# A change to a kernel

A Trainium2 kernel in Tile. Each change is traced through the code before it is run; then its result is given, and at the end why.

## The inputs

From the reference program:

~~~python
D_MODEL = 1024
BATCH = 1
SEQ = 512
DEPTH = 2
N_EVEN = (DEPTH + 1) // 2
N_ODD = DEPTH // 2
A_CHUNK = 128
A_GROUPS = 4
A_WIDTH = D_MODEL // 2
A_GROUP_DIM = A_WIDTH // A_GROUPS
B_HEADS = 8
B_NOPE = 64
B_ROPE = 32
B_VDIM = 64
B_Q_RANK = 384
B_KV_RANK = 256
B_BLOCK = 128
B_WIDTH = B_HEADS * B_VDIM
ROPE_THETA = 10000.0
EVEN_IN = 2 * A_WIDTH + B_Q_RANK + B_KV_RANK + B_ROPE
C_HEADS = 4
C_DK = D_MODEL // 2 // C_HEADS
C_DV = D_MODEL // C_HEADS
C_GATE_RANK = 16
C_GATE_TAU = 16.0
C_CHUNK = 64
ODD_IN = 2 * C_HEADS * C_DK + 2 * C_HEADS * C_DV + C_GATE_RANK
D_FF = 4 * D_MODEL
ALPHA = (2.0 * DEPTH) ** 0.25
BETA = (8.0 * DEPTH) ** -0.25
LN_EPS = 1e-5
kernel_name = "hybrid_gmlp_mla_gla_deepnorm"
_drawn_inputs = setup_inputs
def setup_inputs(seed: int = 0) -> dict:
    key = jax.random.key(seed)
    ks = jax.random.split(key, 26)
    def nrm(k, shape, scale):
        return jax.random.normal(k, shape, jnp.float32) * scale
    def gain(k, shape):
        return 1.0 + nrm(k, shape, 0.02)
    d = D_MODEL
    return {
        "x": nrm(ks[0], (BATCH, SEQ, d), 1.0),
        "positions": jnp.broadcast_to(jnp.arange(SEQ, dtype=jnp.int32), (BATCH, SEQ)),
        "ln1_g": gain(ks[1], (DEPTH, d)),
        "ln1_b": nrm(ks[2], (DEPTH, d), 0.02),
        "ln2_g": gain(ks[3], (DEPTH, d)),
        "ln2_b": nrm(ks[4], (DEPTH, d), 0.02),
        "w_in_even": nrm(ks[5], (N_EVEN, d, EVEN_IN), d ** -0.5),
        "a_w_s": nrm(ks[6], (N_EVEN, A_GROUPS, A_CHUNK, A_CHUNK), A_CHUNK ** -0.5),
        "a_b_s": 1.0 + nrm(ks[7], (N_EVEN, A_GROUPS, A_CHUNK), 0.1),
        "a_ln_g": gain(ks[8], (N_EVEN, A_GROUPS, A_GROUP_DIM)),
        "a_ln_b": nrm(ks[9], (N_EVEN, A_GROUPS, A_GROUP_DIM), 0.02),
        "b_q_norm": gain(ks[10], (N_EVEN, B_Q_RANK)),
        "b_kv_norm": gain(ks[11], (N_EVEN, B_KV_RANK)),
        "b_w_uq": nrm(ks[12], (N_EVEN, B_Q_RANK, B_HEADS * (B_NOPE + B_ROPE)), B_Q_RANK ** -0.5),
        "b_w_ukv": nrm(ks[13], (N_EVEN, B_KV_RANK, B_HEADS * (B_NOPE + B_VDIM)), B_KV_RANK ** -0.5),
        "w_out_even": nrm(ks[14], (N_EVEN, A_WIDTH + B_WIDTH, d), BETA * (A_WIDTH + B_WIDTH) ** -0.5),
        "w_in_odd": nrm(ks[15], (N_ODD, d, ODD_IN), d ** -0.5),
        "c_w_gate": nrm(ks[16], (N_ODD, C_GATE_RANK, C_HEADS * C_DK), C_GATE_RANK ** -0.5),
        "c_b_gate": nrm(ks[17], (N_ODD, C_HEADS * C_DK), 0.1),
        "c_ln_g": gain(ks[18], (N_ODD, C_DV)),
        "c_ln_b": nrm(ks[19], (N_ODD, C_DV), 0.02),
        "w_out_odd": nrm(ks[20], (N_ODD, C_HEADS * C_DV, d), BETA * (C_HEADS * C_DV) ** -0.5),
        "w_ff1": nrm(ks[21], (DEPTH, d, D_FF), d ** -0.5),
        "w_ff2": nrm(ks[22], (DEPTH, D_FF, d), BETA * D_FF ** -0.5),
    }
def setup_inputs(seed=0):
    import zlib
    import numpy as np
    out = dict(_drawn_inputs(seed))
    spreads = {}
    factors = {'a_b_s': 3.214,
     'a_ln_g': 34.892,
     'a_ln_b': 31.459,
     'b_q_norm': 8.0,
     'b_kv_norm': 8.0,
     'c_b_gate': 6.236,
     'c_ln_g': 26.301,
     'c_ln_b': 25.96}
    for name, (base, spread) in spreads.items():
        noise = np.random.default_rng([zlib.crc32(name.encode()), seed]).standard_normal(out[name].shape)
        drawn = base * np.exp(spread * noise) if base else spread * noise
        out[name] = __import__('jax').numpy.asarray(drawn.astype(out[name].dtype))
    for name, factor in factors.items():
        out[name] = (out[name] * factor).astype(out[name].dtype)
    return out
~~~

## The kernel

This version passes the check below. Parts that the changes do not touch are left out, as marked.

~~~python
import itertools
import math
from collections import deque
from contextlib import ExitStack
import numpy as np
import concourse.bass as bass
import concourse.tile as tile
from concourse import mybir
from concourse._compat import with_exitstack
F32 = mybir.dt.float32
F32R = mybir.dt.float32r
I32 = mybir.dt.int32
U8 = mybir.dt.uint8
AF = mybir.ActivationFunctionType
ALU = mybir.AluOpType
P = 128
D = 1024
S = 512
NT = S // P
KD = D // P
DFF = 4 * D
DEPTH = 2
ALPHA = (2.0 * DEPTH) ** 0.25
LN_EPS = 1e-5
A_WIDTH = 512
A_GROUPS = 4
B_HEADS, B_NOPE, B_ROPE, B_VDIM = 8, 64, 32, 64
B_QK = B_NOPE + B_ROPE
B_Q_RANK, B_KV_RANK = 384, 256
ROPE_THETA = 10000.0
HALF = B_ROPE // 2
C_HEADS, C_DK, C_DV = 4, 128, 256
C_GATE_RANK = 16
C_GATE_TAU = 16.0
WIDE, NARROW = (64, 32, 16), (8, 4, 2, 1)
NEG = -1.0e30
MAGIC_RSQRT = float(0x5F3759DF)
MAGIC_ROUND = 1.5 * 2.0**23
WG = 1024
def two_pi_parts():
    rest, parts = 2.0 * math.pi, []
    for _ in range(3):
        e = math.floor(math.log2(rest))
        q = 2.0 ** (e - 7)
        c = math.floor(rest / q) * q
        parts.append(c)
        rest -= c
    return parts + [float(np.float32(rest))]
class Fill:
    def __init__(self):
        self.q = deque()
        self.owed = 0.0
        self.left = 0.0
    def add(self, gen, w):
        self.q.append(gen)
        self.left += w
        return gen
    def _step(self):
        try:
            c = next(self.q[0])
            self.owed -= c
            self.left -= c
        except StopIteration:
            self.q.popleft()
    def run(self, w):
        self.owed = max(self.owed, -2.0) + w
        while self.q and self.owed > 0.0:
            self._step()
    def until(self, gen, w):
        if gen in self.q:
            while gen in self.q:
                self._step()
            self.owed = 0.0
            self.run(w)
    def drain(self):
        while self.q:
            self._step()
        self.owed = self.left = 0.0
@with_exitstack
def trunk(ctx: ExitStack, tc: tile.TileContext, a: dict, out: bass.AP):
    nc = tc.nc
    ctx.enter_context(tc.manual_schedule(engines={mybir.EngineType.PE}))
    const = ctx.enter_context(tc.tile_pool(name="const", bufs=1))
    wp = ctx.enter_context(tc.tile_pool(name="wp", bufs=8))
    sm = ctx.enter_context(tc.tile_pool(name="sm", bufs=6))
    ps = ctx.enter_context(tc.tile_pool(name="ps", bufs=1, space=bass.MemoryType.PSUM))
    XH = const.tile([P, KD, S], F32R, name="XH")
    XL = const.tile([P, KD, S], F32R, name="XL")
    XN = const.tile([P, NT, D], F32, name="XN")
    LG = const.tile([P, D], F32, name="LG")
    LB = const.tile([P, D], F32, name="LB")
    ident = const.tile([P, P], F32, name="ident")
    EPS = const.tile([P, 1], F32, name="EPS")
    nc.vector.memset(EPS, LN_EPS)
    BANKS = {"mm": 3, "sc": 2, "o": 1, "tp": 2}
    cycle = itertools.cycle(["mm", "sc", "mm", "sc", "mm", "o"])
    def bank(name, tag=None):
        tag = tag or next(cycle)
        return ps.tile([P, 512], F32, tag=tag, name=name, bufs=BANKS[tag])
    def granule(src, kb, cols, pool=wp, raw=None):
        n = kb * cols
        if raw is None:
            raw = wp.tile([P, WG], F32, tag="raw", name="raw", bufs=3)
        hi = pool.tile([P, WG], F32R, tag="whi", name="whi")
        lo = pool.tile([P, WG], F32R, tag="wlo", name="wlo")
        nc.sync.dma_start(raw[:, :n].rearrange("p (k c) -> p k c", k=kb), src.rearrange("(k p) c -> p k c", p=P))
        nc.scalar.copy(hi[:, :n], raw[:, :n])
        nc.vector.tensor_tensor(lo[:, :n], raw[:, :n], hi[:, :n].bitcast(F32), ALU.subtract)
        v = lambda x: x[:, :n].rearrange("p (k c) -> p k c", k=kb)
        return v(hi), v(lo)
    def weave(a, b, n):
        live = True
        while live:
            live = False
            for g, m in ((b, 1), (a, n)):
                for _ in range(m):
                    c = next(g, None)
                    if c is None:
                        break
                    live = True
                    yield c
    def granules(w, r0, rows, kb, cols, pool=wp):
        return [granule(w[r:r + kb * P, cols], kb, cols.stop - cols.start, pool) for r in range(r0, r0 + rows, kb * P)]
    def mm3(acc, lh, ll, rh, rl, first, last):
        nc.tensor.matmul(acc, lh, rh, start=first, stop=False)
        nc.tensor.matmul(acc, lh, rl, start=False, stop=False)
        nc.tensor.matmul(acc, ll, rh, start=False, stop=last)
    def split(hi, lo, src):
        nc.scalar.copy(hi, src)
        nc.vector.tensor_tensor(lo, src, hi.bitcast(F32), ALU.subtract)
    def rsqrt_(var, n, eps=LN_EPS):
        v = sm.tile([P, n], F32, tag=f"nv{n}", name="nv")
        w = sm.tile([P, n], F32, tag=f"nw{n}", name="nw")
        y = sm.tile([P, n], F32, tag=f"ny{n}", name="ny")
        t = sm.tile([P, n], F32, tag=f"nt{n}", name="nt")
        nc.vector.tensor_scalar(v, var, eps, None, ALU.add)
        nc.vector.tensor_scalar(w, var, eps, -0.5, ALU.add, ALU.mult)
        nc.vector.tensor_scalar(y.bitcast(I32), v.bitcast(I32), -0.5, MAGIC_RSQRT, ALU.mult, ALU.add)
        for _ in range(3):
            if n == 1:
                nc.vector.tensor_scalar(t, y, y, w, ALU.mult, ALU.mult)
            else:
                nc.vector.tensor_tensor(t, y, y, ALU.mult)
                nc.vector.tensor_tensor(t, t, w, ALU.mult)
            nc.vector.scalar_tensor_tensor(y, t, 1.5, y, ALU.add, ALU.mult)
        return y
    def tb(t):
        return slice(t * P, (t + 1) * P)
    def to_xT(src, k0, nk, t):
        for k in range(0, nk, 4):
            m = min(4, nk - k)
            pt = bank("xt", "tp")
            for j in range(m):
                nc.tensor.transpose(pt[:, j * P:(j + 1) * P], src[:, (k + j) * P:(k + j + 1) * P], ident)
            split(XH[:, k0 + k:k0 + k + m, tb(t)], XL[:, k0 + k:k0 + k + m, tb(t)],
                  pt[:, :m * P].rearrange("p (k c) -> p k c", k=m))
    def load_ln(g, b):
        nc.sync.dma_start(LG, g.partition_broadcast(P))
        nc.sync.dma_start(LB, b.partition_broadcast(P))
    def new_stats():
        return [sm.tile([P, 2, 6], F32, tag="st", name="st", bufs=8) for _ in range(NT)]
    def add_cols(t, cols, acc, first, stats=()):
        x = XN[:, t, cols]
        nc.vector.scalar_tensor_tensor(x, x, ALPHA if first else 1.0, acc, ALU.mult, ALU.add)
        n = (cols.stop - cols.start) // max(1, len(stats))
        for i, st in enumerate(stats):
            nc.vector.bn_stats(st, x[:, i * n:(i + 1) * n])
    def add_half(t, n, acc, first, stats):
        add_cols(t, slice(n * 512, (n + 1) * 512), acc, first, [stats[t][:, n]] if stats else ())
    def ln_block(t, stats):
        x = XN[:, t, :]
        mv = sm.tile([P, 2], F32, tag="mv", name="mv")
        nc.vector.bn_aggr(mv, stats)
        nc.vector.scalar_tensor_tensor(x, x, mv[:, 0:1], LG, ALU.subtract, ALU.mult)
        rs = rsqrt_(mv[:, 1:2], 1)
        nc.vector.scalar_tensor_tensor(x, x, rs, LB, ALU.mult, ALU.add)
    def ln_store(t, stats):
        x = XN[:, t, :]
        mv = sm.tile([P, 2], F32, tag="mv", name="mv")
        nc.vector.bn_aggr(mv, stats)
        ls = sm.tile([P, 8], F32, tag="mv", name="ls")
# ... lines 182 to 184 left out
        for c in (slice(0, 512), slice(512, D)):
            nc.vector.scalar_tensor_tensor(x[:, c], x[:, c], mv[:, 0:1], LG[:, c], ALU.subtract, ALU.mult)
        nc.vector.reciprocal(y, q)
        nc.vector.tensor_scalar(z, y, y, w, ALU.mult, ALU.mult)
        nc.vector.scalar_tensor_tensor(rs, z, 1.5, y, ALU.add, ALU.mult)
        for c in (slice(0, 512), slice(512, D)):
            nc.vector.scalar_tensor_tensor(x[:, c], x[:, c], rs, LB[:, c], ALU.mult, ALU.add)
            nc.sync.dma_start(out[tb(t), c], x[:, c])
    def norms(mm, stats, bt=None):
        for t in range(NT):
            mm(t, 0, 0, KD)
            yield
            mm(t, 1, 0, 6)
            if t > 0:
                (bt or block_T)(t - 1)
            mm(t, 1, 6, KD)
            ln_block(t, stats[t])
            yield
    def block_T(t):
        to_xT(XN[:, t, :], 0, KD, t)
    def act_stat(acc, lh, ll, g, per, ks, last):
        for k in ks:
            wh, wl = g[k // per]
            mm3(acc, lh[k], ll[k], wh[:, k % per], wl[:, k % per], k == 0, k == last)
    def in_order():
        return tc.manual_schedule(engines={mybir.EngineType.DVE})
    def xblk(t):
        return [XH[:, k, tb(t)] for k in range(KD)], [XL[:, k, tb(t)] for k in range(KD)]
    HALF_S, HK_, GF = S // 2, KD // 2, 2 * P
    PRODUCTS = {"P1": ("A11", "B11"), "P2": ("A12", "B21"), "p3": ("s4", "B22"), "p4": ("A22", "t4"),
                "p5": ("s1", "t1"), "p6": ("s2", "t2"), "p7": ("s3", "t3")}
    ff_T = {}
    def ff(layer, hp, fp, xp, out_proj, prefetch):
        w1, w2 = a["w_ff1"][layer], a["w_ff2"][layer]
        NG = DFF // 2 // GF
# ... lines 220 to 224 left out
        ops["A21"] = ops["s1"]
        def operand(n, t, src, which=(0, 1)):
            h, l = (z[:, :, (t % 2) * P:(t % 2 + 1) * P] for z in ops[n])
            src = src.rearrange("p (k c) -> p k c", k=HK_)
            if 0 in which:
                nc.scalar.copy(h, src)
            if 1 in which:
                nc.vector.tensor_tensor(l, src, h.bitcast(F32), ALU.subtract)
        def x_T(t):
            if t < 2:
                xs = [fp.tile([P, S], F32, tag="x", name="xr", bufs=4) for _ in range(2)]
            else:
                if t == 2:
                    kept.append(xp.tile([P, 2, 2, S], F32, tag="xk", name="xr2"))
                xs = [kept[0][:, t - 2, h] for h in range(2)]
            for h in range(2):
                pt = bank("xt", "tp")
                for j in range(HK_):
                    nc.tensor.transpose(pt[:, tb(j)], XN[:, t, (h * HK_ + j) * P:(h * HK_ + j + 1) * P], ident)
                xr[t, h] = xs[h]
                nc.scalar.copy(xs[h], pt)
                operand(f"A{1 + t // 2}{1 + h}", t, xs[h], (0, 1) if t < 2 else (0,))
        def x_lo(t):
            for h in range(2):
                operand(f"A{1 + t // 2}{1 + h}", t, xr[t, h], (1,))
        def x_sums():
            SUMS = (("s1", (2, 1), (2, 0), (2, 0)), ("s3", (0, 0), (2, 0), (0, 0)), ("s2", (0, 0), (2, 1), (2, 1)),
                    ("s4", (2, 1), (0, 1), (0, 1)))
            at = {}
            for n, x, y, to in (SUMS[1], SUMS[0], *SUMS[2:]):
                for t in range(2):
                    i, j, k = (xr[z[0] + t, z[1]] for z in (x, y, to))
                    at[n, t] = k
                    nc.vector.tensor_tensor(k, i, j, ALU.add if n == "s2" else ALU.subtract)
                if n in ("s1", "s4"):
                    yield
            for n in ("s1", "s3", "s2", "s4"):
                if n != "s1":
                    ops[n] = (xp.tile([P, HK_, HALF_S], F32R, tag=n + "h", name="sh"),
                              xp.tile([P, HK_, HALF_S], F32R, tag=n + "l", name="sl"))
# ... lines 265 to 272 left out
        BLOCK = {"B11": (0, 0), "B12": (0, 1), "B22": (1, 1), "B21": (1, 0)}
        SUM = {"t1": ("B11", "B12"), "t3": ("B12", "B22"), "t2": ("t1", "B22"), "t4": ("t2", "B21")}
        def load1(g, n):
            for m in (n,) if g == 0 else {"B11": ("B11", "B12"), "B21": ("B21",), "t1": ("B22",)}.get(n, ()):
                if g == 0 and m != "B22":
                    raw = wp.tile([P, WG], F32, tag="raw", name="raw", bufs=3)
                elif g == 0 or m in ("B11", "B12"):
                    raw = xp.tile([P, WG], F32, tag="cr", name="cr", bufs=2)
                else:
                    if g not in kept2:
                        kept2[g] = xp.tile([P, 2, WG], F32, tag="xk", name="cr2")
                    raw = kept2[g][:, m == "B21"]
                raws[g, m] = raw
                nc.sync.dma_start(raw.rearrange("p (k c) -> p k c", k=HK_), w1v(*BLOCK[m], g))
        def sum1(g, n):
            if n in SUM and (g, n) not in raws:
                x, y = SUM[n]
                raws[g, n] = raws[g, x]
                nc.vector.tensor_tensor(raws[g, n], raws[g, x], raws[g, y], ALU.add)
        def pair(spare=None):
            if spare is not None:
                return [xp.tile([P, WG], F32R, tag=t, name="ws", **({"bufs": 2} if t == "cr" else {})) for t in spare]
            return wp.tile([P, WG], F32R, tag="whi", name="whi"), wp.tile([P, WG], F32R, tag="wlo", name="wlo")
        EARLY = {"B11": ("s2h", "s2l"), "B21": ("s3h", "s3l"), "B12": ("s4h", "s4l")}
        LAST = [("s4h", "s4l"), ("s3h", "s3l"), ("s2h", "s2l"), ("cr", "cr")]
        def terms1(g, n):
            sum1(g, n)
            raw = raws[g, n]
            if (g, n) == (0, "B22"):
                his = [hp.tile([P, HK_, P], F32R, tag="hh", name="wh") for _ in range(2)]
                los = [hp.tile([P, HK_, P], F32R, tag="hl", name="wl") for _ in range(2)]
# ... lines 304 to 310 left out
        def load2(c, n, half):
            r = half * 2048 + c * GF
            raw = wp.tile([P, WG], F32, tag="raw", name="raw", bufs=3)
            nc.sync.dma_start(raw.rearrange("p (k c) -> p k c", k=2),
                              w2[r:r + GF, n * 512:(n + 1) * 512].rearrange("(k p) c -> p k c", p=P))
            raws["w2", c, n, half] = raw
        def terms2(c, n, half):
            raw = raws.pop(("w2", c, n, half))
            hi, lo = pair(LAST[(c - NG + 2) * 2 + half] if c >= NG - 2 and n == 1 else None)
            split(hi, lo, raw)
            v = lambda x: x.rearrange("p (k c) -> p k c", k=2)
            got_w["w2", c, n, half] = v(hi), v(lo)
        hq = {}
        turns = itertools.cycle("xq")
        def scratch(g):
            return fp.tile([P, S], F32, name="r", **({"tag": "x", "bufs": 4} if g and next(turns) == "x" else {"tag": "q"}))
        def relu2(g, i, j, src, into=None):
            hh = hp.tile([P, 2, HALF_S], F32R, tag="hh", name="hh")
            hl = hp.tile([P, 2, HALF_S], F32R, tag="hl", name="hl")
            r = into if into is not None else scratch(g)
            f = lambda z: z.rearrange("p j t -> p (j t)")
            nc.scalar.activation(r, src, AF.Relu)
            nc.scalar.activation(r, r, AF.Square)
            nc.scalar.copy(f(hh), r)
            late.append(lambda: nc.vector.tensor_tensor(f(hl), r, f(hh).bitcast(F32), ALU.subtract))
            hq[g][i, j] = hh, hl
        late = []
        def flush():
            while late:
                late.pop(0)()
        banks, state = {}, {}
        RELEASED = {"P1": "a", "P2": "a", "p3": "c", "p4": "d", "p5": "e", "p6": "b", "p7": "d"}
        def mul(acc, op, w, first):
            xh, xl = ops[op]
            his, los = w
            for j in range(2):
                d = acc[:, j * HALF_S:(j + 1) * HALF_S]
                for k in range(HK_):
                    for i, (l, r) in enumerate(((his[j][:, k], xh[:, k]), (his[j][:, k], xl[:, k]), (los[j][:, k], xh[:, k]))):
                        nc.tensor.matmul(d, l, r, start=first and j == k == i == 0, stop=j == 1 and k == HK_ - 1 and i == 2,
                                         skip_group_check=True)
        def plain(i, j, k):
            hq.setdefault(0, {})
            if k == 0:
                banks[0, i, j] = bank("f1")
            mul(banks[0, i, j], f"A{i + 1}{k + 1}", got_w[0, f"B{k + 1}{j + 1}"], k == 0)
            if k == 1:
                relu2(0, i, j, banks[0, i, j])
        def product(g, n):
# ... lines 360 to 367 left out
            V = LG[:, g % 2 * 512:(g % 2 + 1) * 512]
            X = LB[:, g % 2 * 512:(g % 2 + 1) * 512]
            bk = lambda z: banks[g, z]
            hq.setdefault(g, {})
            def step(name, needs, fn):
                if name not in done and needs <= done:
                    done.add(name)
                    fn()
            def c22():
                r = scratch(g)
                nc.vector.tensor_tensor(r, X, bk("d"), ALU.subtract)
                relu2(g, 1, 1, r, r)
            def c12():
                nc.vector.tensor_tensor(bk("c"), X, bk("c"), ALU.subtract)
                relu2(g, 0, 1, bk("c"))
            def c21():
                nc.vector.tensor_tensor(bk("d"), bk("d"), V, ALU.subtract)
                relu2(g, 1, 0, bk("d"))
            step("p1s", {"P1"}, lambda: nc.scalar.copy(V, bk("a")))
            step("V", {"p1s", "p6"}, lambda: nc.vector.tensor_tensor(V, bk("b"), V, ALU.subtract))
            step("X", {"V", "p5"}, lambda: nc.vector.tensor_tensor(X, V, bk("e"), ALU.subtract))
            step("C11", {"P2"}, lambda: relu2(g, 0, 0, bk("a")))
            step("C22", {"X", "p7"}, c22)
            step("C12", {"X", "p3"}, c12)
            step("C21", {"V", "C22", "p4"}, c21)
        def ff2_half(c, n, t):
            acc = bank("f2")
            i, tc_ = t // 2, slice(t % 2 * P, (t % 2 + 1) * P)
            for k in range(4):
                hh, hl = hq[c][i, k // 2]
                wh, wl = got_w["w2", c, n, k // 2]
                mm3(acc, hh[:, k % 2, tc_], hl[:, k % 2, tc_], wh[:, k % 2], wl[:, k % 2], k == 0, k == 3)
            add_half(t, n, acc, c == 0, None)
        LATER = ("P1", "p5", "p7", "p6", "p3", "P2", "p4")
        slots, wseq = [], []
        def put_group(g):
            slots.extend((g, n) for n in LATER)
            wseq.extend((g, n) for n in ("B11", "t1", "t3", "t2", "B22", "B21", "t4"))
        def put_chunk(c):
            slots.extend(("w2", c, n, t) for n in range(2) for t in range(NT))
            wseq.extend(("w2", c, n, h) for n in range(2) for h in range(2))
# ... lines 409 to 411 left out
        for c in range(1, NG - 2):
            for g in (c,) if c < mid else (c, c + 1) if c == mid else (c + 1,):
                put_group(g)
            put_chunk(c)
# ... lines 416 to 420 left out
        place = {w: i for i, w in enumerate(wseq)}
        at = {"load": 0, "terms": 0}
        LOADS, TERMS = 6, 6
        def upto(n, loads=None):
            while at["load"] < min(len(wseq), n + (LOADS if loads is None else loads)):
                w = wseq[at["load"]]
                at["load"] += 1
                (load2(*w[1:]) if w[0] == "w2" else load1(*w))
            while at["terms"] < min(len(wseq), n):
                w = wseq[at["terms"]]
                i = at["terms"]
                at["terms"] += 1
                if w[0] != "w2":
                    sum1(*w)
                if i + 1 < at["load"] and wseq[i + 1][1] in SUM and wseq[i + 1] != (w[0], "t1"):
                    sum1(*wseq[i + 1])
                (terms2(*w[1:]) if w[0] == "w2" else terms1(*w))
        todo = 0
        for _ in out_proj:
# ... lines 440 to 452 left out
        for i, s in enumerate(slots):
            if s[0] == "w2":
                need = max(place["w2", s[1], s[2], 1], place["w2", s[1], s[2], 0])
                if s[1] == 0:
                    next(sums, None)
                    upto(max(need + 1, 8 + i // 2))
                else:
                    upto(min(need + 1 + TERMS, need + 1 + 2 * (s[3] + 1)))
                flush()
# ... lines 462 to 470 left out
        ahead = iter(prefetch or ())
        def close_mm(t, n, acc, o, m, k0, k1):
            i, tc_ = t // 2, slice(t % 2 * P, (t % 2 + 1) * P)
            for k in range(k0, k1):
                c = NG - 2 + k // 4
                hh, hl = hq[c][i, k // 2 % 2]
                wh, wl = got_w["w2", c, n, k // 2 % 2]
                mm3(acc, hh[:, k % 2, tc_], hl[:, k % 2, tc_], wh[:, k % 2, o:o + m], wl[:, k % 2, o:o + m], k == 0, k == KD - 1)
        def close_final():
            for t in range(NT):
                last = t == NT - 1
                st = sm.tile([P, 4, 6], F32, tag="st", name="st", bufs=8)
                for cols in (slice(0, 512), slice(512, 768), slice(768, D)) if last else (slice(0, 512), slice(512, D)):
                    m = cols.stop - cols.start
                    acc = bank("f2")[:, :m]
                    close_mm(t, cols.start // 512, acc, cols.start % 512, m, 0, KD)
                    add_cols(t, cols, acc, False, [st[:, i] for i in range(cols.start // 256, cols.stop // 256)])
                ln_store(t, st)
        def close_blocks():
            stats, accs = new_stats(), {}
            def mm(t, n, k0, k1):
                if k0 == 0:
                    accs[n] = bank("f2")
                close_mm(t, n, accs[n], 0, 512, k0, k1)
                if k1 == KD:
                    add_half(t, n, accs[n], False, stats)
            for _ in norms(mm, stats):
                got.extend(load() for load in itertools.islice(ahead, 1))
        (close_final if layer == DEPTH - 1 else close_blocks)()
        return got
    def even_mixer(mp):
        w_in = a["w_in_even"][0]
        KT = XN[:B_QK].rearrange("p t (h s) -> p (t h) s", s=S)
        V = mp.tile([P, NT, B_HEADS, B_VDIM], F32, name="V")
        UT = mp.tile([P, 4, S], F32, name="UT")
        GQ = mp.tile([P, 640], F32, name="GQ")
        AG, AB, CM = LG[:, :A_WIDTH], LG[:, A_WIDTH:], LB[:, 512:]
        BS = GQ[:, :512].rearrange("p (g t) -> p g t", g=A_GROUPS)
        WST = mp.tile([P, A_GROUPS, P], F32, name="WST")
        POSI = mp.tile([P, NT], I32, name="POSI")
        POS = mp.tile([P, NT], F32, name="POS")
        INV = mp.tile([P, HALF], F32, name="INV")
        ANG = mp.tile([P, NT, HALF], F32, name="ANG")
        KR_ = mp.tile([P, NT, HALF], F32, name="KRD")
        SIN = mp.tile([P, NT, HALF], F32, name="SIN")
        COS = mp.tile([P, NT, HALF], F32, name="COS")
        c0 = 2 * A_WIDTH
        def load_x(t):
            for n in range(2):
                nc.sync.dma_start(XN[:, t, n * 512:(n + 1) * 512], a["x"][0, tb(t), n * 512:(n + 1) * 512])
        nc.sync.dma_start(ident, a["c_ident"])
        load_x(0)
        gkv = [granule(w_in[r:r + 2 * P, c0 + 384:c0 + 672], 2, 288, raw=UT[:, 0:2].rearrange("p f s -> p (f s)") if r == 6 * P else None)
               for r in range(0, D, 2 * P)]
        for t in range(1, NT):
            load_x(t)
        nc.sync.dma_start(GQ[:, :384], a["b_q_norm"][0].partition_broadcast(P))
        nc.sync.dma_start(GQ[:, 384:], a["b_kv_norm"][0].partition_broadcast(P))
        nc.sync.dma_start(POSI, a["positions"][0].rearrange("(t p) -> p t", p=P))
        nc.sync.dma_start(INV, a["c_inv"].partition_broadcast(P))
        def angles():
            nc.vector.tensor_copy(POS, POSI)
            nc.vector.tensor_tensor(ANG, POS.unsqueeze(2).broadcast_to([P, NT, HALF]),
                                    INV.unsqueeze(1).broadcast_to([P, NT, HALF]), ALU.mult)
            nc.vector.tensor_scalar(KR_, ANG, 1.0 / (2.0 * math.pi), MAGIC_ROUND, ALU.mult, ALU.add)
            nc.vector.tensor_scalar(KR_, KR_, -MAGIC_ROUND, None, ALU.add)
            for c in two_pi_parts():
                nc.vector.scalar_tensor_tensor(ANG, KR_, -c, ANG, ALU.mult, ALU.add)
            nc.vector.tensor_scalar(ANG, ANG, 3.1415925, -3.1415925, ALU.min, ALU.max)
            nc.scalar.activation(SIN, ANG, AF.Sin)
            nc.scalar.activation(ANG, ANG, AF.Abs)
            nc.vector.tensor_scalar(ANG, ANG, -1.0, math.pi / 2.0, ALU.mult, ALU.add)
            nc.scalar.activation(COS, ANG, AF.Sin)
        def rope(dst, src, t, h):
            x = src.rearrange("p h (two d) -> p h two d", two=2)
            o = dst.rearrange("p h (two d) -> p h two d", two=2)
            shp = [P, h, 2, HALF]
            m1 = mp.tile([P, 4, 2, HALF], F32, tag="m1", name="m1", bufs=2)
            m2 = mp.tile([P, 4, 2, HALF], F32, tag="m2", name="m2", bufs=2)
            bc = lambda z: z[:, t].unsqueeze(1).unsqueeze(1).broadcast_to(shp)
            nc.vector.tensor_tensor(m1[:, :h], x, bc(COS), ALU.mult)
            nc.vector.tensor_tensor(m2[:, :h], x, bc(SIN), ALU.mult)
            nc.vector.tensor_tensor(o[:, :, 0], m1[:, :h, 0], m2[:, :h, 1], ALU.subtract)
            nc.vector.tensor_tensor(o[:, :, 1], m1[:, :h, 1], m2[:, :h, 0], ALU.add)
        chs = [mp.tile([P, 5, P], F32R, tag="ch", name="ch", bufs=NT) for _ in range(NT)]
        cls = [mp.tile([P, 5, P], F32R, tag="cl", name="cl", bufs=NT) for _ in range(NT)]
        cns, krs = {}, []
        def latent(t, g, k0, nk, n):
            acc = bank("c", "mm")
            r = nk * P
            act_stat(acc[:, :n], *xblk(t), g, 2, range(KD), KD - 1)
            cn = mp.tile([P, 384], F32, tag="cn", name="cn", bufs=3)
            ss = sm.tile([P, 1], F32, tag="ss", name="ss")
            nc.scalar.activation(cn[:, :r], acc[:, :r], AF.Square, scale=float(r) ** -0.5, accum_out=ss)
            rs = rsqrt_(ss, 1)
            nc.vector.scalar_tensor_tensor(cn[:, :r], acc[:, :r], rs, GQ[:, k0 * P:k0 * P + r], ALU.mult, ALU.mult)
            if k0:
                kr = mp.tile([P, 1, B_ROPE], F32, tag="kr", name="kr", bufs=NT)
                rope(kr, acc[:, r:n].unsqueeze(1), t, 1)
                krs.append(kr)
            cns[t, k0] = cn
        def latent_T(t, k0, nk):
            pt = bank("ct", "tp")
            cn = cns.pop((t, k0))
            for j in range(nk):
                nc.tensor.transpose(pt[:, j * P:(j + 1) * P], cn[:, j * P:(j + 1) * P], ident)
            split(chs[t][:, k0:k0 + nk], cls[t][:, k0:k0 + nk], pt[:, :nk * P].rearrange("p (k c) -> p k c", k=nk))
        ckv = lambda t: latent(t, gkv, 3, 2, 288)
        cq = lambda t: latent(t, gq, 0, 3, 384)
        ckv_T = lambda t: latent_T(t, 3, 2)
        cq_T = lambda t: latent_T(t, 0, 3)
        def gelu2(dst, x):
            g = mp.tile([P, S], F32, tag="gl", name="gl", bufs=2)
            nc.scalar.activation(g, x, AF.Square, scale=math.sqrt(0.044715))
            nc.vector.scalar_tensor_tensor(g, g, 1.0, x, ALU.add, ALU.mult)
            nc.scalar.activation(g, g, AF.Tanh, scale=math.sqrt(2.0 / math.pi))
            nc.vector.scalar_tensor_tensor(dst, g, 1.0, x, ALU.add, ALU.mult)
        def u_gen(f, g):
            acc = bank("u", "mm")
            jc = slice(f % 2 * P, (f % 2 + 1) * P)
            for k in range(KD):
                wh, wl = g[k // 4]
                mm3(acc, wh[:, k % 4, jc], wl[:, k % 4, jc], XH[:, k], XL[:, k], k == 0, k == KD - 1)
                if k == KD - 1:
                    gelu2(UT[:, f], acc)
                yield 0.64
        vgs, ybs = {}, {}
        def v_gen(t, g):
            acc = bank("v", "mm")
            xh, xl = xblk(t)
            for k in range(KD):
                act_stat(acc, xh, xl, g, 2, [k], KD - 1)
                if k == KD - 1:
                    v_norm(t, acc)
                yield 0.64
        def v_norm(t, acc):
            vg = mp.tile([P, 5, P], F32, tag="ch", name="vg", bufs=NT)[:, :A_GROUPS]
            gelu2(vg.rearrange("p g d -> p (g d)"), acc)
            st = sm.tile([P, A_GROUPS, 6], F32, tag="st4", name="st4")
            mv = sm.tile([P, A_GROUPS, 2], F32, tag="mv4", name="mv4")
# ... lines 611 to 614 left out
            for i in range(A_GROUPS):
                ag = AG[:, i * P:(i + 1) * P]
                ab = AB[:, i * P:(i + 1) * P]
                nc.vector.scalar_tensor_tensor(vg[:, i], vg[:, i], mv[:, i, 0:1], ag, ALU.subtract, ALU.mult)
                nc.vector.scalar_tensor_tensor(vg[:, i], vg[:, i], rs[:, i:i + 1], ab, ALU.mult, ALU.add)
            vgs[t] = vg
        def mix(t):
            acc = bank("mix", "mm")
            for i in range(A_GROUPS):
                nc.tensor.matmul(acc[:, i * P:(i + 1) * P], vgs[t][:, i], WST[:, i], start=True, stop=True)
            ya = mp.tile([P, A_GROUPS, P], F32, tag="ya", name="ya", bufs=2)
            nc.vector.tensor_tensor(ya, acc.rearrange("p (g t) -> p g t", g=A_GROUPS), BS, ALU.add)
            nc.vector.scalar_tensor_tensor(ya, UT[:, :, tb(t)], 0.5, ya, ALU.mult, ALU.mult)
            split(XH[:, 0:4, tb(t)], XL[:, 0:4, tb(t)], ya)
        def y_T(t):
            to_xT(ybs[t], 4, 4, t)
        def mix_gen(t):
            mix(t)
            yield 0.9
        def yT_gen(t):
            y_T(t)
            yield 0.45
        qns, kns, qts = {}, {}, {}
        def kv_gen(t):
            kn = kns[t] = mp.tile([P, B_HEADS, B_QK], F32, tag="kn", name="kn", bufs=1)
            nc.gpsimd.tensor_copy(kn[:, :, B_NOPE:], krs[t].broadcast_to([P, B_HEADS, B_ROPE]))
            for n in range(2):
                acc = bank("kv", "mm")
                wh, wl = ukv[n]
                for k in range(2):
                    mm3(acc, chs[t][:, 3 + k], cls[t][:, 3 + k], wh[:, k], wl[:, k], k == 0, k == 1)
                av = acc.rearrange("p (h d) -> p h d", h=4)
                nc.scalar.copy(kn[:, 4 * n:4 * n + 4, :B_NOPE], av[:, :, :B_NOPE])
                nc.vector.tensor_copy(V[:, t, 4 * n:4 * n + 4, :], av[:, :, B_NOPE:])
                yield 1.28
        def q_gen(t):
            qn = qns[t] = mp.tile([P, B_HEADS, B_QK], F32, tag="qn", name="qn", bufs=1)
            for n in range(2):
                acc = bank("q", "mm")
                for k in range(3):
                    wh, wl = uq[n][k // 2]
                    mm3(acc[:, :384], chs[t][:, k], cls[t][:, k], wh[:, k % 2], wl[:, k % 2], k == 0, k == 2)
                av = acc[:, :384].rearrange("p (h d) -> p h d", h=4)
                nc.scalar.copy(qn[:, 4 * n:4 * n + 4, :B_NOPE], av[:, :, :B_NOPE])
                rope(qn[:, 4 * n:4 * n + 4, B_NOPE:], av[:, :, B_NOPE:], t, 4)
                yield 1.44
        def head_T(dst, src):
            for n in range(2):
                pt = bank("qkt", "tp")
                for j in range(4):
                    nc.tensor.transpose(pt[:B_QK, j * P:(j + 1) * P], src[:, 4 * n + j, :], ident)
                nc.scalar.copy(dst[:, 4 * n:4 * n + 4, :], pt[:B_QK].rearrange("p (k c) -> p k c", k=4))
                yield 0.43
        def kT_gen(t):
            yield from head_T(KT[:, :, tb(t)], kns[t])
        def qT_gen(t):
            qt = qts[t] = mp.tile([P, B_HEADS, P], F32, tag="qt", name="qt", bufs=3)
            yield from head_T(qt[:B_QK], qns[t])
        prs, pTs, os, dens = {}, {}, {}, {}
        def scores(t, h):
            N = (t + 1) * P
            if h == 0:
                dens[t] = sm.tile([P, B_HEADS], F32, tag="den", name="den")
            sc = bank("sc", "sc")
            nc.tensor.matmul(sc[:, :N], qts[t][:B_QK, h, :], KT[:, h, :N], start=True, stop=True)
            pr = prs[t, h] = mp.tile([P, S], F32, tag="pr", name="pr", bufs=3)
            mx = sm.tile([P, 1], F32, tag="mx", name="mx")
            nc.vector.tensor_tensor_reduce(pr[:, :N], sc[:, :N], CM[:, S - N:], scale=B_QK ** -0.5, scalar=-3.0e38,
                                           op0=ALU.add, op1=ALU.max, accum_out=mx)
            nc.vector.tensor_scalar(mx, mx, -1.0, None, ALU.mult)
            nc.scalar.activation(pr[:, :N], pr[:, :N], AF.Exp, bias=mx, accum_out=dens[t][:, h:h + 1])
        def probs_T(t, h):
            N = (t + 1) * P
            pr = prs.pop((t, h))
            pt = bank("pt", "tp")
            for j in range(t + 1):
                nc.tensor.transpose(pt[:, j * P:(j + 1) * P], pr[:, j * P:(j + 1) * P], ident)
            pT = pTs[t, h] = mp.tile([P, S], F32, tag="pT", name="pT", bufs=2)
            nc.scalar.copy(pT[:, :N], pt[:, :N])
        def weighted(t, h):
            if h == 0:
                os[t] = bank("o", "o").rearrange("p (h d) -> p h d", h=B_HEADS)
            pT = pTs.pop((t, h))
            for j in range(t + 1):
                nc.tensor.matmul(os[t][:, h, :], pT[:, j * P:(j + 1) * P], V[:, j, h, :], start=j == 0, stop=j == t)
            if h == B_HEADS - 1:
                rec = sm.tile([P, B_HEADS], F32, tag="rec", name="rec")
                nc.vector.reciprocal(rec, dens[t])
                yb = mp.tile([P, 5 * P], F32, tag="cl", name="yb", bufs=NT)[:, :512]
                nc.vector.tensor_tensor(yb.rearrange("p (h d) -> p h d", h=B_HEADS), os[t],
                                        rec.unsqueeze(2).broadcast_to([P, B_HEADS, B_VDIM]), ALU.mult)
                ybs[t] = yb
        def heads_of(t):
            return itertools.chain(kT_gen(t), qT_gen(t))
        idle = mp.tile([P, P], F32, tag="cn", name="idle", bufs=3)
        nc.vector.memset(idle, 0.0)
        def warm(n):
            acc = bank("warm", "o")
            for i in range(n):
                nc.tensor.matmul(acc[:, :P], idle, idle, start=True, stop=True)
        warm(6)
        to_xT(XN[:, 0, :], 0, KD, 0)
        warm(10)
        to_xT(XN[:, 1, :], 0, KD, 1)
        angles()
        ckv(0)
        to_xT(XN[:, 2, :], 0, KD, 2)
        ckv(1)
        to_xT(XN[:, 3, :], 0, KD, 3)
        ckv(2)
        ckv_T(0)
        ckv(3)
        ckv_T(1)
        gq = granules(w_in, 0, D, 2, slice(c0, c0 + 384))
        cq(0)
        ckv_T(2)
        cq(1)
        ckv_T(3)
        cq(2)
        cq_T(0)
        cq(3)
        gu = {0: granules(w_in, 0, D, 4, slice(0, 256))}
        ukv = [granule(a["b_w_ukv"][0][:, n * 512:(n + 1) * 512], 2, 512) for n in range(2)]
        uq = [[granule(a["b_w_uq"][0][k0 * P:(k0 + nk) * P, n * 384:(n + 1) * 384], nk, 384)
               for k0, nk in ((0, 2), (2, 1))] for n in range(2)]
        nc.sync.dma_start(LB[:, 512:], a["c_causal"])
        nc.sync.dma_start(AG, a["a_ln_g"][0].rearrange("g d -> (g d)").partition_broadcast(P))
        nc.sync.dma_start(AB, a["a_ln_b"][0].rearrange("g d -> (g d)").partition_broadcast(P))
        nc.sync.dma_start(BS.rearrange("p g t -> p (g t)"), a["a_b_s"][0].rearrange("g t -> (g t)").partition_broadcast(P))
        WS = mp.tile([P, A_GROUPS, P], F32, tag="ya", name="ws", bufs=2)
# ... lines 745 to 750 left out
        for g in range(A_GROUPS):
            nc.tensor.transpose(wst[:, g * P:(g + 1) * P], WS[:, g], ident)
        nc.scalar.copy(WST.rearrange("p g t -> p (g t)"), wst)
        cq_Ts = map(cq_T, (1, 2, 3))
        for g, n in ((kv_gen(0), None), (cq_Ts, 1), (u0, 3), (q_gen(0), None), (cq_Ts, 1), (u0, None), (cq_Ts, 1),
                     (weave(heads_of(0), u1, 1), None)):
            for _ in itertools.islice(g, n):
                pass
        steps = [(t, h) for t in range(NT) for h in range(B_HEADS)]
        def u_later(f):
            if f == 2:
                gu[2] = granules(w_in, 0, D, 4, slice(256, 512))
            yield from u_gen(f, gu[f // 2 * 2])
        vw = []
        def v_later(t):
            if t == 0:
                vw.extend(granules(w_in, 0, D, 2, slice(A_WIDTH, 2 * A_WIDTH)))
            yield from v_gen(t, vw)
        segments = (
            lambda: [(kv_gen(1), 2.56), (q_gen(1), 2.88), (kT_gen(1), 0.86), (kv_gen(2), 2.56), (qT_gen(1), 0.86),
                     (q_gen(2), 2.88), (kT_gen(2), 0.86)],
            lambda: [(kv_gen(3), 2.56), (qT_gen(2), 0.86), (q_gen(3), 2.88), (kT_gen(3), 0.86), (u_later(2), 5.12),
                     (qT_gen(3), 0.86)],
            lambda: [(u_later(3), 5.12), (v_later(0), 5.12), (v_later(1), 5.12)],
            lambda: [(v_later(2), 5.12), (mix_gen(0), 0.9), (yT_gen(0), 0.45), (mix_gen(1), 0.9), (yT_gen(1), 0.45),
                     (v_later(3), 5.12), (mix_gen(2), 0.9), (yT_gen(2), 0.45)],
        )
        out_gs, out_accs = [], {}
        def out_begin():
            acc = bank("op", "mm")
            for k in range(KD):
                act_stat(acc, *xblk(0), out_gs, 2, [k], KD - 1)
                yield 0.64
            out_accs[0, 0] = acc, KD
# ... lines 785 to 804 left out
        for t in range(NT):
            load_x(t)
        return mix, y_T, out_gs, out_accs
    def out_steps(gs, stats, accs):
        def mm(t, n, k0, k1):
            if (t, n) not in accs:
                accs[t, n] = bank("op"), 0
            acc, done = accs[t, n]
            act_stat(acc, *xblk(t), gs[n], 2, range(max(k0, done), k1), KD - 1)
            if k1 == KD:
                add_half(t, n, acc, True, stats)
        return norms(mm, stats, lambda t: ff_T["now"](t))
    def out_proj_even(left):
        mix, y_T, gs0, accs = left
        w = a["w_out_even"][0]
        load_ln(a["ln1_g"][0], a["ln1_b"][0])
        gs = gs0, granules(w, 0, D, 2, slice(512, D))
        stats = new_stats()
        steps = out_steps(gs, stats, accs)
        next(steps)
        mix(3)
        y_T(3)
        return steps
    def odd_mixer(mp, v0_granules):
        w_in = a["w_in_odd"][0]
        HK, HV = C_HEADS * C_DK, C_HEADS * C_DV
        V = mp.tile([P, NT, HV], F32, name="V1")
        G = mp.tile([P, NT, HV], F32, name="G1")
        R2 = 2 * C_GATE_RANK
        WGR = LG[:3 * R2, :S]
        CG, CB, RST = LB[:, :C_DV], LB[:, C_DV:2 * C_DV], LB[:, 2 * C_DV:]
        BG = mp.tile([P, C_HEADS], F32, name="BG")
        MK = mp.tile([P, 5, P], U8, name="MK")
        SC = 1.0 / C_GATE_TAU
        SLOT = 2.8
        ZB = 2
        done = set()
        def nat_gen(dst, c0, n, ts, g, gated):
            for t in ts:
                acc = bank("vg", "sc")
                xh, xl = xblk(t)
                d = dst[:, t, n * 512:(n + 1) * 512]
                for k in range(KD):
                    act_stat(acc, xh, xl, g, 2, [k], KD - 1)
                    if k == KD - 1 and gated:
                        th = mp.tile([P, S], F32, tag="e", name="th", bufs=3)
                        nc.scalar.activation(th, acc, AF.Tanh, scale=0.5)
                        nc.vector.scalar_tensor_tensor(d, th, 1.0, acc, ALU.add, ALU.mult)
                    elif k == KD - 1:
                        nc.scalar.copy(d, acc)
                    if k == KD - 1:
                        done.add((gated, t, n))
                    yield 0.64
        def nat(dst, c0, n, gated=False, ts=range(NT), g=None):
            g = g or granules(w_in, 0, D, 2, slice(c0 + n * 512, c0 + (n + 1) * 512))
            yield from nat_gen(dst, c0, n, ts, g, gated)
        qks = {}
        def qk_gen(h):
            kq = qks[h] = mp.tile([P, 2 * S + 2 * WIDE[0]], F32, tag="kq", name="kq", bufs=2)
            for dst, c0, scale in ((kq[:, S:2 * S], h * P, C_DK ** -0.5), (kq[:, :S], HK + h * P, 1.0)):
                wh, wl = granule(w_in[:, c0:c0 + P], KD, P)
                acc = bank("qk", "sc")
                for k in range(KD):
                    mm3(acc, wh[:, k], wl[:, k], XH[:, k], XL[:, k], k == 0, k == KD - 1)
                    if k == KD - 1:
                        nc.scalar.mul(dst, acc, scale)
                    yield 0.64
        bs = {}
        def gates(wz):
            es = []
            for h in range(C_HEADS):
                lg = bank("lg", ("mm", "mm", "mm", "o")[h])
                nc.tensor.matmul(lg, wz[:, h * P:(h + 1) * P], wz[:, S:], start=True, stop=True)
                e = mp.tile([P, S], F32, tag="b", name="b", bufs=C_HEADS)
                la = mp.tile([P, S], F32, tag=("at", "qb", "kh", "at")[h], name="la", bufs=3)
# ... lines 880 to 890 left out
        def chunk_steps(h):
            kq, b = qks[h], bs[h]
            k_, q = kq[:, :S], kq[:, S:2 * S]
            at = mp.tile([P, NT, P], F32, tag="at", name="at", bufs=3)
# ... lines 895 to 898 left out
            def prepare(H):
# ... lines 900 to 902 left out
                e = mp.tile([P, S], F32, tag="e", name="e", bufs=3)
# ... lines 904 to 906 left out
                x = mp.tile([P, S], F32, tag="xl", name="xl", bufs=2)
# ... lines 908 to 938 left out
            qb = mp.tile([P, S], F32, tag="qb", name="qb", bufs=3)
            e = mp.tile([P, S], F32, tag="e", name="e", bufs=3)
# ... lines 941 to 943 left out
            ebl = sm.tile([P, NT], F32, tag="ebl", name="ebl")
            nc.scalar.activation(ebl.unsqueeze(2), bl, AF.Exp, scale=SC)
            e2 = mp.tile([P, S], F32, tag="e", name="e2", bufs=3)
# ... lines 947 to 955 left out
            kh = mp.tile([P, NT, P], F32, tag="kh", name="kh", bufs=3)
            nc.scalar.copy(kh[:, :NT - 1].rearrange("p c d -> p (c d)"), pt[:, :(NT - 1) * P])
            heads[h] = (at, qb, kh, ebl)
        def head_out(h, tag="mm"):
# ... lines 960 to 962 left out
            for c2 in range(0, NT, 2):
                op = bank("o1", tag).rearrange("p (c d) -> p c d", c=2)
                bst = sm.tile([P, 2, 6], F32, tag="bs", name="bs")
                mv = sm.tile([P, 2, 2], F32, tag="mv2", name="mv2")
                for c in (c2, c2 + 1):
                    o = op[:, c - c2]
                    sn = None
                    if c < NT - 1:
                        u = bank("su", "o")[:, :C_DV]
                        nc.tensor.matmul(u, kh[:, c], V[:, c, hv], start=True, stop=True)
                        sn = mp.tile([P, C_DV], F32, tag="state", name="state", bufs=3)
# ... lines 974 to 985 left out
                nm = sm.tile([P, 2], F32, tag="nm", name="nm")
                nc.vector.scalar_tensor_tensor(nm, mv[:, :, 0], -1.0, rs, ALU.mult, ALU.mult)
                z = mp.tile([P, 2, C_DV], F32, tag="z", name="z", bufs=ZB)
# ... lines 989 to 1009 left out
        mraw = wp.tile([P, WG], F32, tag="raw", name="mraw", bufs=3)
# ... lines 1011 to 1014 left out
        zraw = wp.tile([P, WG], F32, tag="raw", name="zraw", bufs=3)[:, :KD * C_GATE_RANK]
        zraw = zraw.rearrange("p (k c) -> p k c", k=KD)
        zw = wp.tile([P, WG], F32R, tag="whi", name="zw")[:, :3 * KD * R2]
        zw = zw.rearrange("p (k r two c) -> p k r two c", k=KD, r=3, two=2)
        wz = wp.tile([P, WG], F32R, tag="wlo", name="wz")[:3 * R2]
# ... lines 1020 to 1025 left out
        acc = bank("zg", "sc")[:3 * R2]
# ... lines 1027 to 1063 left out
        def y_T(t, h0, nh):
            to_xT(G[:, t, h0 * C_DV:(h0 + nh) * C_DV], 2 * h0, 2 * nh, t)
        def part(t, n):
            acc = bank("op", "mm")
            for k in range(4):
                act_stat(acc, *xblk(t), gs[n], 2, [k], KD - 1)
                yield 0.64
            accs[t, n] = acc, 4
        def early():
            y_T(0, 0, 2)
            yield 0.43
            y_T(1, 0, 2)
            yield 0.43
            yield from part(0, 0)
            y_T(2, 0, 2)
            yield 0.43
            y_T(3, 0, 2)
            yield 0.43
            yield from part(1, 0)
            yield from part(0, 1)
# ... lines 1084 to 1096 left out
    with tc.tile_pool(name="m0", bufs=1) as mp:
# ... lines 1098 to 1100 left out
    with (tc.tile_pool(name="h0", bufs=8) as hp, tc.tile_pool(name="f0", bufs=2) as fp,
          tc.tile_pool(name="x0", bufs=1) as xp, in_order()):
        v0 = ff(0, hp, fp, xp, steps, load_v0)
    with tc.tile_pool(name="m1", bufs=1) as mp:
        steps = out_proj_odd(odd_mixer(mp, v0))
    with (tc.tile_pool(name="h1", bufs=8) as hp, tc.tile_pool(name="f1", bufs=2) as fp,
          tc.tile_pool(name="x1", bufs=1) as xp, in_order()):
# ... lines 1108 to 1121 left out
_INS = ["x", "positions", "ln1_g", "ln1_b", "ln2_g", "ln2_b", "w_in_even", "a_w_s", "a_b_s", "a_ln_g", "a_ln_b",
        "b_q_norm", "b_kv_norm", "b_w_uq", "b_w_ukv", "w_out_even", "w_in_odd", "c_w_gate", "c_b_gate", "c_ln_g",
        "c_ln_b", "w_out_odd", "w_ff1", "w_ff2"]
def kernel(**inputs):
# ... lines 1126 to 1130 left out
    for name in _INS + sorted(consts):
        arr = np.ascontiguousarray(inputs[name] if name in inputs else consts[name])
        arrays[f"in_{name}"] = arr
        args[name] = nc.dram_tensor(f"in_{name}", arr.shape, mybir.dt.from_np(arr.dtype), kind="ExternalInput").ap()
    out = nc.dram_tensor("out_0", (1, S, D), F32, kind="ExternalOutput").ap()
# ... lines 1136 to 1140 left out
~~~

## The check

Each version is built for the chip and then run in the instruction-level simulator with its race detector on. The run must end, and the outputs must be finite and agree with the reference within bounds. A version can fail by a data race, a semaphore race, a deadlock, NaN or inf, wrong values, a read of memory that it has not written, or a refusal by the build. The simulator fills memory that was never written with NaN and refuses most reads of bytes that still belong to an earlier tile. Tile gives a tile its slot at its first write; tiles of one tag take their slots in the order in which the code first writes them, while other ready work may be reordered; a deadlock over slots is found when the kernel is built.

## Change 1, to the kernel above

~~~diff
--- before.py
+++ after.py
@@ -97,15 +97,15 @@
     def bank(name, tag=None):
         tag = tag or next(cycle)
         return ps.tile([P, 512], F32, tag=tag, name=name, bufs=BANKS[tag])
-    def granule(src, kb, cols, pool=wp, raw=None):
+    def granule(src, kb, cols, pool=wp, raw=None, later=None):
         n = kb * cols
         if raw is None:
             raw = wp.tile([P, WG], F32, tag="raw", name="raw", bufs=3)
         hi = pool.tile([P, WG], F32R, tag="whi", name="whi")
         lo = pool.tile([P, WG], F32R, tag="wlo", name="wlo")
         nc.sync.dma_start(raw[:, :n].rearrange("p (k c) -> p k c", k=kb), src.rearrange("(k p) c -> p k c", p=P))
-        nc.scalar.copy(hi[:, :n], raw[:, :n])
-        nc.vector.tensor_tensor(lo[:, :n], raw[:, :n], hi[:, :n].bitcast(F32), ALU.subtract)
+        make = lambda: split(hi[:, :n], lo[:, :n], raw[:, :n])
+        make() if later is None else later.append(make)
         v = lambda x: x[:, :n].rearrange("p (k c) -> p k c", k=kb)
         return v(hi), v(lo)
     def weave(a, b, n):
@@ -520,7 +520,9 @@
                 nc.sync.dma_start(XN[:, t, n * 512:(n + 1) * 512], a["x"][0, tb(t), n * 512:(n + 1) * 512])
         nc.sync.dma_start(ident, a["c_ident"])
         load_x(0)
-        gkv = [granule(w_in[r:r + 2 * P, c0 + 384:c0 + 672], 2, 288, raw=UT[:, 0:2].rearrange("p f s -> p (f s)") if r == 6 * P else None)
+        terms = []
+        gkv = [granule(w_in[r:r + 2 * P, c0 + 384:c0 + 672], 2, 288, later=terms,
+                       raw=UT[:, 0:2].rearrange("p f s -> p (f s)") if r == 6 * P else None)
                for r in range(0, D, 2 * P)]
         for t in range(1, NT):
             load_x(t)
@@ -713,11 +715,14 @@
             for i in range(n):
                 nc.tensor.matmul(acc[:, :P], idle, idle, start=True, stop=True)
         warm(6)
-        to_xT(XN[:, 0, :], 0, KD, 0)
-        warm(10)
-        to_xT(XN[:, 1, :], 0, KD, 1)
+        with tc.manual_schedule(engines={mybir.EngineType.Activation, mybir.EngineType.DVE}):
+            to_xT(XN[:, 0, :], 0, KD, 0)
+            for make in terms:
+                make()
+            warm(8)
+            ckv(0)
+            to_xT(XN[:, 1, :], 0, KD, 1)
         angles()
-        ckv(0)
         to_xT(XN[:, 2, :], 0, KD, 2)
         ckv(1)
         to_xT(XN[:, 3, :], 0, KD, 3)
~~~

### Trace

1. Hunks in order.
 - `granule` gains `later=None`. Its two term instructions become `make = lambda: split(hi[:, :n], lo[:, :n], raw[:, :n])`, run at once or appended to `later`. It touches tags raw (3 slots), whi and wlo (8 slots each), ACT and DVE.
 - `even_mixer`: `terms = []`, and the four gkv granules get `later=terms`. UT[:, 0:2] still serves as raw for r == 6 * P.
 - Start of the mixer: `to_xT` for t = 0, the four `make()`, `warm(8)` in place of `warm(10)`, `ckv(0)` and `to_xT` for t = 1 now sit under `tc.manual_schedule` for Activation and DVE. `angles()` now follows `ckv(0)`; before it preceded it. Banks of tags tp (2), o (1), mm (3) are touched.

2. Does the lambda bind the right tiles? `hi`, `lo`, `raw`, `n` are locals of each `granule` call, so four calls give four closures and none shares a loop variable. `split` issues `nc.scalar.copy(hi, src)` and `nc.vector.tensor_tensor(lo, src, hi.bitcast(F32), ALU.subtract)`. With hi sliced to [:, :n] (n = 2*288 = 576), these are the operands of the removed lines. `split` is defined later in `trunk` than `granule`, but it is looked up at the call, which comes after both definitions. This closes at `def split(hi, lo, src)`.

3. Do the raw slots hold out? Granules r = 0, 256, 512 take three raw slots, filled by DMA; r = 768 uses UT through the `raw=` argument. No fourth raw tile is asked for before the terms run: the next granules are `gq = granules(w_in, 0, D, 2, ...)`, after `ckv(3)`. The whi/wlo tags get four tiles each out of eight, first written in `make()` order 0..3, and gq adds four more. UT is next written in `u_gen` by `gelu2(UT[:, f], acc)`, later in code, so the tracked dependency holds that write behind the terms' reads. No slot cycle arises here.

4. Who writes the weights before `ckv(0)` reads them? `for make in terms: make()` stands ahead of `ckv(0)`, so hi and lo of all four granules are written before `act_stat(acc[:, :n], *xblk(t), g, 2, range(KD), KD - 1)` reads them. For k = 0 the granule index is 0, for k = 3 it is 1, and for k = 7 it is 3, with k % 2 inside each. XH and XL for t = 0 come from `to_xT(XN[:, 0, :], 0, KD, 0)`, which is also earlier. XN[:, 0] and ident come by DMA before that. These reads have their writers.

5. Could the manual order on ACT, DVE and PE lock up? On PE: `warm(6)`, eight transposes into two tp banks, `warm(8)` into the o bank, 24 matmuls of `ckv(0)` into an mm bank, then eight transposes for t = 1. On ACT and DVE: two splits of to_xT(0), four term pairs, the Square, the rsqrt chain, normalization and rope, then the splits for t = 1. Transposes for t = 1 need the two tp banks freed by the splits for t = 0, which come first on both engines. `ckv(0)` needs terms, which need only DMA. The order of each engine agrees with the code order and with the data, so no circular wait is visible among these.

6. `warm(8)` versus `warm(10)`: each matmul is `start=True, stop=True` on `idle`, which `nc.vector.memset(idle, 0.0)` wrote, and no one reads acc. The count affects only time. `idle` shares tag cn (3 buffers) with the `cn` tiles of latent: idle plus cn for t = 0 and 1 fills three, and cn for t = 2 takes idle's slot after its last matmul, the end of `warm(8)`. That last use stays earlier in code.

7. Now every input of `ckv(0)` on the elementwise side. `ckv = lambda t: latent(t, gkv, 3, 2, 288)`, so k0 = 3, nk = 2, r = 256, n = 288.
 - Square: reads acc[:, :256], writes cn and ss through accum_out.
 - `rsqrt_(ss, 1)`: v, w, y, t are all written before use.
 - Scale: GQ[:, 384:640], written by the DMA of `b_kv_norm`, issued before.
 - `if k0:` is true for 3, so `rope(kr, acc[:, r:n].unsqueeze(1), t, 1)` runs with t = 0.

8. Inside `rope`: `nc.vector.tensor_tensor(m1[:, :h], x, bc(COS), ALU.mult)` and `nc.vector.tensor_tensor(m2[:, :h], x, bc(SIN), ALU.mult)`, where `bc` takes `z[:, t]`, so COS[:, 0] and SIN[:, 0] are read, 16 columns on 128 partitions. Who writes them? The printed writers are `nc.scalar.activation(SIN, ANG, AF.Sin)` and `nc.scalar.activation(COS, ANG, AF.Sin)`, both inside `angles()`. Are these run before? In the former order the lines were `angles()` then `ckv(0)`. In the new order `ckv(0)` is inside the `with` block and `angles()` is the first line after it. `angles` is a plain function, called once in the printed code, and nothing earlier writes COS or SIN: the tiles are made by `mp.tile([P, NT, HALF], F32, name="COS")` with no memset and no DMA.

9. Could the scheduler still put the Sin activations ahead of the rope? Dependencies are built from trace order: the read is traced first, so the later write is at most a write after a read and must follow it. The manual order also fixes DVE within the block. On no schedule do the correct sines reach `rope` for t = 0. COS and SIN also have no slot at that time, as a slot comes with the first write, so the read falls on bytes never written under that name.

10. What would follow if the read went through: m1 and m2 would take NaN, `krs[0]` would carry it into `kn[:, :, B_NOPE:]` by the gpsimd copy in `kv_gen(0)`, then into KT and all scores. That is a consequence of the read, not an earlier event. `ckv(1)` to `ckv(3)` stand after `angles()` and have their tables.

11. Remaining places: ANG, KR_ and POS are used only in `angles()`, unaffected. LG/LB rows are not used in this stretch. Other callers of `granule` leave `later` at None and run `make()` at once, as before. SBUF grows by nothing: no new tile is made.

12. Weighing. The deferral of the terms, the slots and the engine order all close. The move of `ckv(0)` ahead of `angles()` does not: `rope` for t = 0 reads COS and SIN with no earlier write, certain on every schedule, and comes before any NaN in a later product could be noticed. The forecast is a read of never-written memory; a lesser chance is that it surfaces as NaN or as a refusal of the builder for a tile read before it is written.

Verdict before the run: it reads memory that it has not written, or goes out of bounds (chance of passing: 3 in 100).

### Result

The version read memory that it had not written, or went out of bounds.

~~~text
RuntimeError: Attempt to read data for sbuf tensor COS_90 (id: 23) accessed memory that's uninitialized
~~~

## Trying a fix

Step 8 found this: the message's `COS_90` is the tile COS that `rope` reads for t = 0. A repair must trace `angles()` before `ckv(0)`; placing the call inside the ordered block keeps the deferred terms and the early `ckv(0)`.

~~~diff
--- before.py
+++ after.py
@@ -721,7 +721,7 @@
                 make()
             warm(8)
+            angles()
             ckv(0)
             to_xT(XN[:, 1, :], 0, KD, 1)
-        angles()
         to_xT(XN[:, 2, :], 0, KD, 2)
         ckv(1)
~~~

Both tables are now written before the only reads that lacked a writer, and `angles()` waits only for the loads of POSI and INV, which need nothing from `ckv(0)`. No tile is added. The new risk is the fixed ACT and DVE order, which now carries the angle chain; it agrees with the data order, so a circular wait is unlikely. A second fault hidden by the early stop remains possible. Chance of passing: 91 in 100.

The patched version passed the check.

The pass confirms that the patch cures the fault; the patched version was not run on a chip. It orders more than the tables need: Square, the rsqrt chain and the splits for t = 1 also follow the angle chain. By the printed code, issuing only the rope of t = 0 after `angles()` would also supply the tables, so the sentence that a repair must trace `angles()` before `ckv(0)` was too strict; that variant was not tried. The forecast's "waits only for the loads of POSI and INV" holds for data; the block also puts the earlier splits and terms first.

## Why change 1 failed

The rule that stopped the run is the checker's, shown by the message: bytes never written may not be read by an instruction such as this `nc.vector.tensor_tensor`. Tile derives dependencies from the traced order, so a write traced after a read can only be ordered behind it. In the first kernel `angles()` stood before `ckv(0)`, and that order alone supplied the tables.

On a chip (not run) the rope of token block 0 would use whatever bytes lay in SBUF, since the sines are computed afterwards; its rotated keys would be wrong, so the chip is harmed too.

The trace in hindsight. Step 8 decided it by asking who writes the two tables before `rope` at t = 0, and step 9 closed the escape through rescheduling; both hold. The result settles the doubt left in step 12: the fault surfaced as an uninitialized read, neither as NaN nor as a build refusal.

Step 5 has one false clause. It lists the rope of t = 0 in the order of ACT and DVE and says that this order agrees with the data, but the rope's tables come from the Sin activations, which that order leaves until after the block. Its finding of no circular wait does not depend on that clause.

To carry over. When a call is moved ahead of another for earlier issue, follow it through every helper it calls and check that each table read there, such as COS and SIN in `rope`, is written by code still traced before it.
